# A change to a kernel

A Trainium2 kernel in raw Bass. Each change is traced through the code before it is run; then its result is given, and at the end why.

## The inputs

From the reference program:

~~~python
D_MODEL = 1024
BATCH = 1
SEQ = 256
DEPTH = 2
GRID_W = 64
CTX_LEN = 256
HEAD_DIM = 64
ROPE_THETA = 10000.0
EPS = 1e-6
NEG_INF = -1e30
Q_BLOCK = 128
POOL_GROUPS = 4
POOL_GROUP_DIM = 64
POOL_DIM = POOL_GROUPS * POOL_GROUP_DIM
POOL_WINDOWS = (2, 4, 8, 16)
B_Q_HEADS = 12
B_KV_HEADS = 4
D_IN_EVEN = POOL_DIM + (B_Q_HEADS + 2 * B_KV_HEADS) * HEAD_DIM
D_MIX_EVEN = POOL_DIM + B_Q_HEADS * HEAD_DIM
C_Q_HEADS = 16
C_KV_HEADS = 4
WINDOW = 128
D_IN_ODD = (C_Q_HEADS + 2 * C_KV_HEADS) * HEAD_DIM
D_MIX_ODD = C_Q_HEADS * HEAD_DIM
PEER_HEADS = 8
PEER_NKEYS = 128
PEER_N_EXPERTS = PEER_NKEYS * PEER_NKEYS
PEER_DKEY = 256
PEER_TOPK = 16
PEER_CHUNK = 128
N_EVEN = (DEPTH + 1) // 2
N_ODD = DEPTH // 2
kernel_name = "hybrid_pool_gqa_swa_peer_dit"
_drawn_inputs = setup_inputs
def setup_inputs(seed: int = 0) -> dict:
    key = jax.random.key(seed)
    ks = jax.random.split(key, 24)
    D = D_MODEL
    nrm = jax.random.normal
    f32 = jnp.float32
    return {
        "x": nrm(ks[0], (BATCH, SEQ, D), f32),
        "c": nrm(ks[1], (BATCH, D), f32),
        "ctx": nrm(ks[2], (BATCH, CTX_LEN, D), f32),
        "c_ctx": nrm(ks[3], (D,), f32),
        "ada_w": nrm(ks[4], (DEPTH, D, 6 * D), f32) * (0.5 * D ** -0.5),
        "ada_b": nrm(ks[5], (DEPTH, 6 * D), f32) * 0.02,
        "norm1_g": 1.0 + 0.05 * nrm(ks[6], (DEPTH, D), f32),
        "norm2_g": 1.0 + 0.05 * nrm(ks[7], (DEPTH, D), f32),
        "final_g": 1.0 + 0.05 * nrm(ks[8], (D,), f32),
        "e_w_in": nrm(ks[9], (N_EVEN, D, D_IN_EVEN), f32) * D ** -0.5,
        "e_q_norm_g": 1.0 + 0.05 * nrm(ks[10], (N_EVEN, HEAD_DIM), f32),
        "e_k_norm_g": 1.0 + 0.05 * nrm(ks[11], (N_EVEN, HEAD_DIM), f32),
        "e_pool_w": nrm(ks[12], (N_EVEN, POOL_GROUPS, POOL_GROUP_DIM, POOL_GROUP_DIM), f32) * POOL_GROUP_DIM ** -0.5,
        "e_pool_scale": 1.0 + 0.1 * nrm(ks[13], (N_EVEN, POOL_DIM), f32),
        "e_w_out": nrm(ks[14], (N_EVEN, D_MIX_EVEN, D), f32) * D_MIX_EVEN ** -0.5,
        "o_w_in": nrm(ks[15], (N_ODD, D, D_IN_ODD), f32) * D ** -0.5,
        "o_sink": nrm(ks[16], (N_ODD, C_Q_HEADS), f32) * 0.5,
        "o_w_out": nrm(ks[17], (N_ODD, D_MIX_ODD, D), f32) * D_MIX_ODD ** -0.5,
        "p_w_q": nrm(ks[18], (DEPTH, D, PEER_HEADS * PEER_DKEY), f32) * D ** -0.5,
        "p_keys1": nrm(ks[19], (DEPTH, PEER_NKEYS, PEER_DKEY // 2), f32) * (PEER_DKEY // 2) ** -0.5,
        "p_keys2": nrm(ks[20], (DEPTH, PEER_NKEYS, PEER_DKEY // 2), f32) * (PEER_DKEY // 2) ** -0.5,
        "p_u": nrm(ks[21], (DEPTH, PEER_N_EXPERTS, D), f32) * D ** -0.5,
        "p_v": nrm(ks[22], (DEPTH, PEER_N_EXPERTS, D), f32),
    }
def setup_inputs(seed=0):
    import zlib
    import numpy as np
    out = dict(_drawn_inputs(seed))
    spreads = {}
    factors = {'e_q_norm_g': 3.848, 'e_k_norm_g': 4.708, 'o_sink': 32.169}
    for name, (base, spread) in spreads.items():
        noise = np.random.default_rng([zlib.crc32(name.encode()), seed]).standard_normal(out[name].shape)
        drawn = base * np.exp(spread * noise) if base else spread * noise
        out[name] = jnp.asarray(drawn.astype(out[name].dtype))
    for name, factor in factors.items():
        out[name] = (out[name] * factor).astype(out[name].dtype)
    return out
~~~

## The kernel

This version passes the check below. Parts that the changes do not touch are left out, as marked.

~~~python
from contextlib import ExitStack
import concourse.bass as bass
from concourse import mybir
F32 = mybir.dt.float32
U32 = mybir.dt.uint32
I32 = mybir.dt.int32
ALU = mybir.AluOpType
ACT = mybir.ActivationFunctionType
AX = mybir.AxisListType
P = 128
D = 1024
KC = D // P
DEPTH = 2
LAT, CTX, PART = 0, 1, 2
HD = 64
NKV = 4
QH = (12, 16)
QOFF = (256, 0)
KOFF, VOFF, DIN = 1024, 1280, 1536
CW = 512
WSLOTS = 3
EARLY_ROWS = (3, 5, 7, 10, 12, 14)
# ... lines 23 to 28 stand in the diff
NKEYS = 128
NEXP = NKEYS * NKEYS
NU = NV = 8
STEPS1 = 129
# ... lines 33 to 38 left out
SH1, SC1, G1, SH2, SC2, G2 = range(6)
HALVES = 12
PAIR01 = 9
ORDER = ((2, 3, 0, 1), (0, 1))
def units(l):
    return [(tt, h) for tt in range(2) for h in range(0, QH[l], 2)]
def att_close(l, st, lo, n, between):
    s = [("attA", l, st, lo), ("attA", l, st, lo + 1), ("attM", l, st, lo), ("attM", l, st, lo + 1), ("attR", l, st, lo)]
    for i in range(lo, n):
        s += [("attA", l, st, i + 2)] if i + 2 < n else []
        s += [("attB", l, st, i)]
        s += [("attC", l, st, i - 1)] if i > lo else []
        s += [("attM", l, st, i + 2)] if i + 2 < n else []
        s += [("attR", l, st, i + 1)] if i + 1 < n else []
        s += [("attV", l, st, i - 1)] if i > lo else []
        s += between.get(i, [])
    return s + [("attC", l, st, n - 1), ("attV", l, st, n - 1)]
def att_wide(f, l, st, start, lo, hi):
    for i in range(lo, hi):
        n = start + i - lo
        f.setdefault(n + 3, []).append(("attV", l, st, i))
        f.setdefault(n + 2, []).extend([("attR", l, st, i), ("attB", l, st, i), ("attC", l, st, i)])
        f.setdefault(n + 1, []).append(("attM", l, st, i))
        f.setdefault(n, []).append(("attA", l, st, i))
def choices(l, tile):
    pairs = [(h, h + 1) for h in range(0, PH, 2)]
    return [(0,), (1,)] + pairs[1:] if tile == ORDER[l][0] else pairs
def choice(l, tile, h):
    return ("topk", l, tile, next(heads for heads in choices(l, tile) if h in heads))
def choose(f, l, tile, heads, steps):
    for n, item in zip(steps, [("topk", l, tile, heads, p) for p in range(3)] + [("ixT", l, tile, heads), ("ixD", l, tile, heads)]):
        f.setdefault(n, []).append(item)
def put(f, n, *items):
    f.setdefault(n, []).extend(items)
def out_blocks(f, l, tiles, start):
    for c in range(D // CW):
        put(f, start + 2 * c, ("out", l, tiles, c))
        put(f, start + 2 * c + 1, ("outD", l, tiles, c))
# ... lines 77 to 87 left out
                s += fills.get(n, [])
                n += 1
    return s + [("experts_end", l)]
# ... lines 91 to 102 stand in the diff
    choose(f, l, t, (2, 3), steps)
def front0():
    ctx = (2, 3)
    s = [("prep",), ("ada", 0, 0, 2), ("adaT", 0, 0, 2), ("adaD", 0, 0, 2)]
    s += [("normA", 0, 1, 2), ("normA", 0, 1, 3), ("normB", 0, 1, 2), ("normB", 0, 1, 3)]
    s += [("ada", 0, 2, 2), ("adaT", 0, 2, 2), ("adaD", 0, 2, 2)]
    s += [("hT", 0, 1, ctx), ("in", 0, 2, ctx), ("ada", 0, 4, 2)]
    s += [("rope", 0, t, "k", p) for t in ctx for p in range(2)]
# ... lines 111 to 171 stand in the diff
    choose(f, 0, 1, (4, 5), (93, 94, 96, 97, 98))
    choose(f, 0, 1, (6, 7), (104, 105, 106, 107, 108))
    put(f, 73, ("normA", 1, 1, 2), ("normA", 1, 1, 3))
# ... lines 175 to 181 left out
    for n, c in zip((103, 105, 107), (2, 0, 1)):
        put(f, n, ("in", 1, c, (0,)))
    put(f, 110, ("rope", 1, 0, "qk", 1))
# ... lines 185 to 198 stand in the diff
def fills1():
    first, second = (0,), (1,)
    f = {}
# ... lines 202 to 215 left out
    for heads, n in zip(((6, 7), (0, 1), (2, 3), (4, 5)), (24, 25, 27, 29)):
# ... lines 217 to 224 left out
SCHEDULE = front0() + gather_stages(0, fills0()) + front1() + gather_stages(1, fills1()) + [("normA", 1, 3, 1), ("normB", 1, 3, 1)]
AT = {s: i for i, s in enumerate(SCHEDULE)}
# ... lines 227 to 232 left out
KV1 = ("in", 1, 2, (1,))
# ... lines 234 to 243 left out
        elif k in ("ada", "in", "poolA", "poolB"):
# ... lines 245 to 280 left out
def work_banks():
    banks, before, user, freed = {}, {}, {}, {b: (-1, b) for b in range(4)}
    for n, (name, eng, place, release, count) in enumerate(WORK):
        free = sorted((x for x in range(4) if freed[x][0] <= place), key=lambda x: (name[0] == "ixT" and x < 2, freed[x]))
        b = (0, 1) if count == PAIR01 else tuple(free[:count])
        assert all(x in free for x in b) and len(b) == min(count, 2), name
        banks[name] = b
        before[name] = sorted({user[x] for x in b if x in user}, key=str)
        user.update({x: name for x in b})
        freed.update({x: (release, n) for x in b})
    return banks, before
# ... lines 292 to 297 stand in the diff
def block_order():
# ... lines 299 to 334 stand in the diff
         *[(("wr", s, a), "uv"[a], STEPS1 + 33, STEPS1 + 65) for s in range(WSLOTS) for a in range(2)]]
def gather_rows():
    rows, order, fills, used, last = {}, {}, {}, {}, {}
# ... lines 338 to 341 left out
        order[row, w] = len(rows)
# ... lines 343 to 345 left out
        last[w] = (kind, n)
# ... lines 347 to 361 left out
class Count:
    def __init__(self, sem, names):
        self.sem, self.pos = sem, {n: i + 1 for i, n in enumerate(names)}
    def at(self, *name):
        return self.pos[name]
def program(nc, t):
# ... lines 368 to 370 left out
    with es:
        def sb(name, shape, dt=F32):
            return es.enter_context(nc.sbuf_tensor(name, shape, dt))
        def sem(name):
            return es.enter_context(nc.semaphore(name))
        X = sb("X", [P, 4, D])
        H = sb("H", [P, 4, D])
        HTS = [sb(n, [P, KC, 2 * P]) for n in ("HTL", "HTC")]
        BC = sb("BC", [P, 5, D])
        SCR = sb("SCR", [P, 4096])
        WR = sb("WR", [P, WSLOTS, KC // 2, CW])
        RING = sb("RING", [P, NU + NV, D])
# ... lines 383 to 391 left out
        YT = [[r_.rearrange("p (c n) -> p c n", c=8) for r_ in rows]
              for rows in ((H[:, 0, :], SCR[:, 1024:2048], RING[:, 0, :], H[:, 0, :]), (H[:, 0, :], SCR[:, 3072:4096]))]
        SC = SCR[:, :].rearrange("p (t s n) -> p t s n", t=2, s=16)
        PR = {(0, CTX): SCR[:, 2048:3072], (0, LAT): SCR[:, 0:1024], (1, LAT): SCR[:, 2048:4096]}
        PT = {(0, CTX): SCR[:, 3072:4096], (0, LAT): H[:, 3, :], (1, LAT): H[:, 2:4, :].rearrange("p a b -> p (a b)")}
        PR, PT = [{k: v.rearrange("p (r h n) -> p r h n", h=2, n=256 if k[1] == CTX else 512) for k, v in b.items()} for b in (PR, PT)]
        PM = SCR[:, 0:2048].rearrange("p (i g n) -> p i g n", i=2, g=4)
        PL = [r_.rearrange("p (g n) -> p g n", g=2) for r_ in (H[:, 2, 512:1024], RING[:, 9, 0:512])]
        PR[1, PART], PT[1, PART] = PR[1, LAT], PT[1, LAT]
        YP = SCR[:, 0:1024]
        M1, L1, MN, AL, SN, RN = (SCR[:, 1024 + 16 * k:1040 + 16 * k] for k in range(6))
        P2 = SCR[:, 2048:4096].rearrange("p (h n) -> p h n", h=16)
        PT2 = H[:, 2:4, :].rearrange("p a b -> p (a b)").rearrange("p (h n) -> p h n", h=16)
        CG = H[:, 2, 0:512].rearrange("p (t q c n) -> p t q c n", t=2, q=2, c=2)
# ... lines 406 to 456 left out
        WT = sb("WT", [P, 2, TOPK])
        acc = es.enter_context(nc.psum_tensor("acc", [P, 2, D], F32))
# ... lines 459 to 465 stand in the diff
        consts = sem("consts")
        exp_c, silu_done = sem("exp_c"), sem("silu_done")
        norms = [s[1:] for s in named("normA")]
        sumsq = Count(sem("sumsq"), norms)
        sqrted = Count(sem("sqrted"), norms)
        normed = Count(sem("normed"), [s[1:] for s in named("normB")])
# ... lines 472 to 476 left out
        maxed = Count(sem("maxed"), [s[1:] for s in named("attM", "restM")])
        expd = Count(sem("expd"), [s[1:] for s in named("attM", "restE")])
# ... lines 479 to 486 left out
        dotted, gelud, weighted, vsum, updated = (sem(n) for n in ("dotted", "gelud", "weighted", "vsum", "updated"))
# ... lines 488 to 493 left out
        def evac(name):
            if name in act_count:
                return act_evac, act_count[name]
            if name in dve_count:
                return dve_evac, dve_count[name]
            return expd.sem, expd.at(*name[1:])
        def made(name):
            return product, work[name] + 1
# ... lines 502 to 510 left out
        blk = {n: i for i, n in enumerate(BLOCKS)}
# ... lines 512 to 521 left out
        def emptied(row, step):
            return taken_out(*LAST_IN[next(w for w, e in enumerate(EXTRA) if e[0] == row and e[2] <= step < e[3])])
        def slot_rows(slot):
            if slot < WSLOTS:
                return WR[:, slot, :, :]
# ... lines 527 to 535 stand in the diff
            if name == KV1 + (1,):
                return made(KV1 + ("V",))
            halves = [s + (b,) for s in named("ada", "in", "out") for b in range(2 * s[3] - 1 if s[0] == "ada" else 1)]
# ... lines 539 to 547 left out
            return "attC", l, st, max(i for i, (tt, _) in enumerate(units(l)) if 2 * st + tt in tiles)
# ... lines 549 to 551 left out
            return next(s for s in named("hT") if s[1:3] == (l, which) and tile in s[3])
# ... lines 553 to 559 left out
        def _(sp):
            srcs = {"ada": t["ada_w"], "out": (t["e_w_out"], t["o_w_out"]), "in": (t["e_w_in"], t["o_w_in"]),
                    "score": t["p_w_q"]}
            for i, name in enumerate(BLOCKS):
                slot, _, before = SLOTS[i]
                if i == 2:
                    sp.dma_start(X[:, 2:4, :], ctx_d[0].rearrange("(a p) d -> p a d", p=P)).then_inc(loaded["ctx"], 16)
                if name == ("ada", 0, 4, 2, 0):
                    sp.dma_start(RC[:, :, :, :], t["rope"]).then_inc(loaded["small"], 16)
                    sp.dma_start(GN[:, 0, :], t["e_q_norm_g"].partition_broadcast(P)[:, 0, :]).then_inc(loaded["small"], 16)
                    sp.dma_start(GN[:, 1, :], t["e_k_norm_g"].partition_broadcast(P)[:, 0, :]).then_inc(loaded["small"], 16)
                    sp.dma_start(SK[:, :], t["o_sink"].partition_broadcast(P)[:, 0, :]).then_inc(loaded["small"], 16)
# ... lines 572 to 574 left out
                    with nc.allow_non_contiguous_dma(reason="256 words"):
                        sp.dma_start(PS[:, :], t["e_pool_scale"][0].rearrange("(j p) -> p j", p=P)).then_inc(loaded["small"], 16)
                if name == ("ada", 0, 6, 2, 0):
                    sp.dma_start(PM[:, :, :, :], t["pool_m"]).then_inc(loaded["pm"], 16)
                if name == ("out", 0, (2,), 1, 0):
                    sp.dma_start(X[:, 0:2, :], x_d[0].rearrange("(a p) d -> p a d", p=P)).then_inc(loaded["x"], 16)
# ... lines 581 to 591 stand in the diff
                    sp.wait_ge(vsum, 32 * TOPK)
# ... lines 593 to 598 stand in the diff
                    c, jh = name[2] + jh // 2, jh % 2
                w = srcs[kind][l][0] if kind in ("in", "out") else srcs[kind][l]
                sp.dma_start(slot_rows(slot), w.rearrange("(j p) n -> p j n", p=P)[:, 4 * jh:4 * jh + 4, c * CW:(c + 1) * CW]).then_inc(blk_in[slot], 16)
            sp.wait_ge(*evac(("out", 1, (1,), D // CW - 1)))
            sp.dma_start(G1B, t["final_g"].partition_broadcast(P)).then_inc(final_gain, 16)
            for tile in range(2):
                sp.wait_ge(normed.sem, normed.at(1, 3, tile))
                sp.dma_start(out_d[0, tile * P:tile * P + P, :], H[:, 2 + tile, :]).then_inc(stored, 16)
            sp.wait_ge(stored, 32)
        @block.gpsimd
        def _(pool):
# ... lines 610 to 619 left out
            tables = {"u": t["p_u"].rearrange("l n d -> (l n) d"), "v": t["p_v"].rearrange("l n d -> (l n) d")}
            given = set()
            def opened(w):
                (what, *which), first = EXTRA[w][0], EXTRA[w][2]
                if what == "bc":
                    if first == 0:
# ... lines 626 to 632 stand in the diff
                if what == "h":
                    return evac(("hT", 0, 1, (0, 1), 3))
                if what == "htc":
                    return made(("xin", 0, 3)) if first == 35 else made(("in", 1, 2, (2, 3)))
# ... lines 637 to 643 stand in the diff
                    given.add((n // 512, row))
                    users = [b for b, x in zip(BLOCKS, SLOTS) if x[0] == row_slot(n // 512, row[1])]
                    if users:
                        pool.wait_ge(*block_used(users[-1]))
                if before != -1:
                    pool.wait_ge(*(taken_out(*before) if isinstance(before, tuple) else opened(before)))
# ... lines 650 to 657 left out
            def turned(l, c):
                tile, h = ORDER[l][(c - 32 * l) // PH], c % PH
                pool.wait_ge(*evac(("ixT",) + choice(l, tile, h)[1:]))
# ... lines 661 to 680 left out
        def _(dve):
            last = [None, 0]
# ... lines 683 to 690 left out
            def after():
                dve.wait_ge(*last[0])
            def taken(ins, name):
                op(ins, *evac(name))
            def ready(name):
                dve.wait_ge(*made(name))
# ... lines 697 to 708 left out
            def dots(c, q):
# ... lines 710 to 716 left out
            def update(l, tile):
# ... lines 718 to 720 left out
                if n == 0:
                    dve.wait_ge(*evac(("bc", 0, CTX, G2, 1)))
                elif (l, tile) in ((0, 0), (1, 0)):
                    dve.wait_ge(*evac(("bc", l, LAT, G2, 1)))
                for hf in range(2):
                    cols = slice(512 * hf, 512 * hf + 512)
                    if hf == 1:
                        dve.wait_ge(vsum, (n + 1) * PH * TOPK)
# ... lines 729 to 743 left out
            for s in SCHEDULE:
# ... lines 745 to 798 left out
                elif kind == "normA":
                    _, l, which, tile = s
                    if (l, which) == (0, 1):
                        dve.wait_ge(loaded["x" if tile < 2 else "ctx"], 16)
# ... lines 803 to 821 left out
                elif kind == "rope":
                    _, l, tile, which, part = s
                    st, tt = tile // 2, tile % 2
                    nh = {"qk": 16 if l == 0 else 20, "q": 12 if l == 0 else 16, "k": 4}[which]
                    first = {"qk": QOFF[l], "q": QOFF[l], "k": KOFF}[which]
# ... lines 827 to 839 left out
                    if part == 1 and l == 0:
                        dve.wait_ge(hsqrt.sem, hsqrt.at("rope", l, tile, which, 0))
# ... lines 842 to 961 left out
                elif kind == "outD":
                    _, l, tiles, b = s
                    name = ("out",) + s[1:]
                    dve.wait_ge(*evac(("bc", l, tiles[0] // 2, G1, 1)))
# ... lines 966 to 975 left out
                elif kind == "topk":
                    _, l, tile, heads, part = s
# ... lines 978 to 984 left out
                    if part == 0:
                        dve.wait_ge(*evac(score_of(l, tile, heads[-1])))
# ... lines 987 to 991 left out
                    elif part == 1:
                        for dst, src in ((CA, TV), (CI, TF)):
                            o = 0
                            for r0, nr, ncol in CAND:
                                out = dst[:, hs, o:o + nr * ncol].rearrange("p h (a b) -> p h a b", a=nr)
                                first = src[:, 0, hs, r0:r0 + nr].unsqueeze(3).to_broadcast([P, nh, nr, ncol])
                                second = src[:, 1, hs, 0:ncol].unsqueeze(2).to_broadcast([P, nh, nr, ncol])
# ... lines 999 to 1028 left out
                elif kind == "ixD":
                    _, l, tile, heads = s
                    name = ("ixT", l, tile, heads)
# ... lines 1032 to 1038 left out
                        ready(("xin", l, tile))
# ... lines 1040 to 1052 left out
        def _(act):
            def taken(ins, name):
                ins.then_inc(act_evac, 1)
            def ready(name):
                act.wait_ge(*made(name))
# ... lines 1058 to 1068 left out
            for s in SCHEDULE:
# ... lines 1070 to 1085 left out
                elif kind == "hT":
                    _, l, which, tiles = s
                    st, n = tiles[0] // 2, len(tiles) * P
                    if s == ("hT", 1, 1, (2, 3)):
                        for a in range(2):
                            act.wait_ge(*emptied(("htc", a), 35))
# ... lines 1092 to 1103 left out
                elif kind == "in":
                    _, l, c, tiles = s
                    st = tiles[0] // 2
                    if (l, st) == (0, LAT):
                        act.wait_ge(*evac(("out", 0, (3,), D // CW - 1)))
# ... lines 1109 to 1122 stand in the diff
                        parts = [(QKVL[:, tt, c * CW:(c + 1) * CW], 0, 512)] if st == LAT else \
                            [(UN[:, tt, :], 0, 256), (QNC[:, tt, 0:256], 256, 512)] if c == 0 else \
                            [(QNC[:, tt, 256:768], 0, 512)] if c == 1 else [(KN[l][:, tt, :], 0, 256), (VC[:, tt, :], 256, 512)]
# ... lines 1126 to 1128 left out
                elif kind == "poolA":
# ... lines 1130 to 1132 left out
                    taken(nc.scalar.activation(PL[st][o:o + 64, g // 2, :], bank(s)[o:o + 64, 0:256], ACT.Copy), s)
                elif kind == "poolB":
# ... lines 1135 to 1141 stand in the diff
                                                   scale=PS[o:o + 64, g // 2:g // 2 + 1])
                    taken(ins, s)
                elif kind == "rope" and s[4] == 0:
# ... lines 1145 to 1147 left out
                elif kind == "tqk":
                    _, l, tile, which = s
                    cols = slice(tile % 2 * P, tile % 2 * P + P)
# ... lines 1151 to 1157 stand in the diff
                        dst = HTS[tile // 2][:, 4 * j:4 * j + n, cols] if which == "q" else KTS[l][tile // 2][:, :, (tile % 2) * P:(tile % 2) * P + P]
                        taken(nc.scalar.activation(dst, bank(s + (j,))[:, 0:n * P].rearrange("p (c n) -> p c n", c=n), ACT.Copy), s + (j,))
# ... lines 1160 to 1169 left out
                        ins = nc.scalar.activation(probs(PR, l, st, i)[:, hh, 0:384 if st == PART else None], att_scores(name)[:, hh, :], ACT.Exp,
                                                   bias=m[:, 1, hh:hh + 1], scale=SCALE, accum_out=m[:, 2, hh:hh + 1])
                    ins.then_inc(expd.sem, 1)
# ... lines 1173 to 1179 stand in the diff
                            ready(s + (hh,))
                            taken(nc.scalar.activation(probs(PT, l, st, i)[:, hh, 0:n], bank(s + (hh,))[:, 0:n], ACT.Copy), s + (hh,))
# ... lines 1182 to 1189 left out
                elif kind == "restT":
                    _, a = s
                    if a == 0:
                        act.wait_ge(*emptied(("h", 0), 89))
# ... lines 1194 to 1205 left out
                elif kind == "bc":
# ... lines 1207 to 1210 left out
                    if (l, st, v) == (0, LAT, G1):
                        act.wait_ge(*evac(("out", 0, (3,), D // CW - 1)))
                    if (l, v) == (1, G1):
                        act.wait_ge(*evac(("out", 0, (0, 1), D // CW - 1)))
# ... lines 1215 to 1217 left out
                elif kind == "score":
                    _, l, tiles, heads = s
# ... lines 1220 to 1247 left out
        def _(pe):
            n_work = [0]
            def begin(name):
# ... lines 1251 to 1253 left out
                for b in BEFORE[name]:
                    pe.wait_ge(*evac(b))
# ... lines 1256 to 1258 left out
            def weights(name):
                slot, count, _ = SLOTS[blk[KEPT.get(name[:-1], name[:-1]) + name[-1:]]]
                pe.wait_ge(blk_in[slot], 16 * count)
# ... lines 1262 to 1264 left out
            def vsums(c, q):
                n, h = c // PH, c % PH
                if q == 0:
                    pe.wait_ge(*evac(("wT", c)))
# ... lines 1269 to 1273 left out
                for hf in range(2):
                    for g in range(4):
# ... lines 1276 to 1279 left out
                        if hf == 1:
                            ins.then_inc(vsum, 1)
                        elif (h, q) == (PH - 1, 3):
                            ins.then_inc(half_sum, 1)
            for s in SCHEDULE:
# ... lines 1285 to 1309 left out
                elif kind == "adaT":
                    _, l, k, n = s
                    pe.wait_ge(*evac(("ada", l, k, n)))
                    o = begin(s)
                    for i in range(4):
                        ins = nc.tensor.matmul(o[:, 2 * n * i:2 * n * (i + 1)], MROW[:, named("ada").index(("ada", l, k, n)) % 2, i * P:i * P + P],
                                               SEL[:, 0:2 * n], start=True, stop=True)
# ... lines 1317 to 1329 left out
                elif kind == "in":
                    _, l, c, tiles = s
                    tokens = turned_in(l, 1, tiles[-1])
                    if s == KV1:
                        o = begin(s + ("K",))
                        for jh in range(2):
                            pe.wait_ge(*evac(tokens + (jh,)))
# ... lines 1337 to 1343 left out
                    for jh in range(2):
                        pe.wait_ge(*evac(tokens + (len(tokens[3]) * (jh + 1) - 1,)))
# ... lines 1346 to 1363 left out
                elif kind == "tqk":
# ... lines 1365 to 1368 left out
                    else:
                        pe.wait_ge(roped.sem, roped.at(l, tile, "qk" if (l, tile, "qk") in roped.pos else which))
# ... lines 1371 to 1382 left out
                elif kind == "attA":
# ... lines 1384 to 1387 left out
                    pe.wait_ge(*evac(("tqk", l, tile, "q", 1)))
                    for k_tile in {CTX: (2, 3), LAT: (0, 1, 2, 3), PART: (0, 2, 3)}[st]:
                        pe.wait_ge(*evac(("tqk", l, k_tile, "k", 0)))
                    begin(s)
                    if not wide(l, st, i) and i >= 2:
                        pe.wait_ge(*evac(s[:3] + (i - 2,)))
# ... lines 1394 to 1417 left out
                elif kind == "attC":
# ... lines 1419 to 1422 left out
                    pe.wait_ge(*evac(("attB", l, st, i, 1 if wide(l, st, i) else 0)))
# ... lines 1424 to 1445 left out
                elif kind == "restA":
                    _, a = s
                    begin(s)
                    pe.wait_ge(*evac(("tqk", 1, 1, "k", 0)))
# ... lines 1450 to 1462 left out
                elif kind == "restC":
                    _, a = s
                    pe.wait_ge(*evac(("restB", a, 1)))
# ... lines 1466 to 1472 left out
                elif kind == "restT":
                    _, a = s
                    pe.wait_ge(*evac(("restC", a)))
# ... lines 1476 to 1479 left out
                elif kind == "poolA":
                    _, st, g = s
                    q0 = 64 * (g % 2)
                    pe.wait_ge(loaded["pm"], 16 if st == CTX else 32)
# ... lines 1484 to 1489 left out
                elif kind == "poolB":
# ... lines 1491 to 1493 left out
                    pe.wait_ge(*evac(("poolA", st, g)))
# ... lines 1495 to 1506 left out
                elif kind == "out":
                    _, l, tiles, b = s
                    st = tiles[0] // 2
                    pe.wait_ge(*evac(attended(l, st, tiles)))
                    if l == 0:
                        pe.wait_ge(*evac(("poolB", st, 3)))
# ... lines 1513 to 1522 left out
                elif kind == "score":
                    _, l, tiles, heads = s
# ... lines 1525 to 1527 left out
                    for h in heads if len(tiles) == 1 else ():
                        o = begin(s + ("Q", h))
                        for j in range(KC):
                            if h == heads[0] and j % 4 == 0:
                                pe.wait_ge(*evac(tokens + (j // 4,)))
# ... lines 1533 to 1535 left out
                    for h in heads if len(tiles) == 1 else ():
                        pe.wait_ge(*evac(s + ("Q", h)))
# ... lines 1538 to 1541 left out
                    for h in heads if len(tiles) == 1 else ():
                        pe.wait_ge(*evac(s + ("T", h)))
# ... lines 1544 to 1550 left out
                    for h in heads:
                        o = begin(s + ("Q", h))
                        for half in range(2):
                            cols = slice((2 * (h % 2) + half) * P, (2 * (h % 2) + half + 1) * P)
                            for j in range(KC):
                                if (h, half, j % 4) == (heads[0], 0, 0):
                                    pe.wait_ge(*evac(tokens + (len(tokens[3]) * (j // 4 + 1) - 1,)))
# ... lines 1558 to 1569 left out
                elif kind == "ixT":
                    _, l, tile, heads = s
                    pe.wait_ge(chosen.sem, chosen.at("topk", l, tile, heads))
# ... lines 1573 to 1602 left out
def shape_constants(seq, head_dim):
# ... lines 1604 to 1607 left out
    rope = np.zeros((2, 128, 2, head_dim), np.float32)
# ... lines 1609 to 1624 left out
def kernel(**inputs):
# ... lines 1626 to 1630 left out
    rope, pool_m = shape_constants(256, 64)
# ... lines 1632 to 1639 left out
~~~

## The check

Each version is built for the chip and then run in the instruction-level simulator with its race detector on. The run must end, and the outputs must be finite and agree with the reference within bounds. A version can fail by a data race, a semaphore race, a deadlock, NaN or inf, wrong values, a read of memory that it has not written, or a refusal by the build. The simulator fills memory that was never written with NaN and refuses most reads of bytes that still belong to an earlier tile.

## Change 1, to the kernel above

~~~diff
--- before.py
+++ after.py
@@ -23,6 +23,10 @@
 EARLY_DOTS, EARLY_SUMS = ((3, 4, 5), (6, 7, 8))
 XSLOT = WSLOTS + len(EARLY_ROWS)
 RSLOTS = tuple(range(XSLOT + 1, XSLOT + 9))
+LSLOT, USLOT, VSLOT = (RSLOTS[-1] + n for n in (1, 2, 3))
+HOMES = {("in", 0, 1, (2,)): (LSLOT, USLOT), ("ada", 1, 2, 1): (0, 1), ("ada", 1, 3, 1): (2, 3), ("ada", 0, 8, 2): (6, 7, 8, VSLOT),
+         ("ada", 0, 10, 2): (4, 5, LSLOT, USLOT), ("ada", 1, 0, 2): (3, 4, 5, USLOT),
+         ("out", 0, (2,), 0): (VSLOT, 6), ("out", 0, (2,), 1): (7, 8), ("score", 0, (2,), (0,)): (0, 1), ("score", 0, (2,), (2, 3)): (2, LSLOT)}
 EPS = 1e-6
 PH = 8
 TOPK = 16
@@ -91,12 +95,15 @@
 def first_choice(l, tiles, then=()):
     t = ORDER[l][0]
     heads = choices(l, t)[0]
-    s = [("score", l, tiles, heads), ("xin", l, t), *[("topk", l, t, heads, p) for p in range(3)]]
-    s += [("score", l, tiles, (1,)), ("topk", l, t, (1,), 0), ("topk", l, t, (1,), 1)]
+    first = [("topk", l, t, heads, p) for p in range(3)]
+    s = [("score", l, tiles, heads), ("xin", l, t), *first[0:2]]
+    s += [("score", l, tiles, (1,)), first[2]]
+    s += [("topk", l, t, (1,), 0), ("topk", l, t, (1,), 1)]
     return s + [("score", l, tiles, (2, 3)), *then]
 def next_choices(f, l, t, steps):
-    put(f, 0, ("ixT", l, t, (0,)))
-    put(f, 1, ("ixD", l, t, (0,)))
+    heads = choices(l, t)
+    put(f, 0, ("ixT", l, t, heads[0]))
+    put(f, 1, ("ixD", l, t, heads[0]))
     put(f, 0, ("topk", l, t, (1,), 2))
     put(f, 1, ("ixT", l, t, (1,)))
     put(f, 2, ("ixD", l, t, (1,)))
@@ -111,61 +118,60 @@
     s += [("in", 0, 0, ctx), ("adaT", 0, 4, 2), ("adaD", 0, 4, 2), ("ada", 0, 6, 2)]
     s += [("poolA", CTX, 0), ("poolA", CTX, 1), ("tqk", 0, 2, "k"), ("tqk", 0, 3, "k"), ("poolA", CTX, 2), ("poolA", CTX, 3)]
     s += [("in", 0, 1, (2,)), ("rope", 0, 2, "q", 0), ("rope", 0, 2, "q", 1), ("in", 0, 1, (3,)), ("adaT", 0, 6, 2), ("adaD", 0, 6, 2)]
-    s += [("poolB", CTX, g) for g in range(4)]
-    s += [("tqk", 0, 2, "q")]
-    s += att_close(0, CTX, 0, 12, {0: [("rope", 0, 3, "q", 0)], 1: [("rope", 0, 3, "q", 1), ("ada", 0, 8, 2)], 2: [("tqk", 0, 3, "q")],
-                                   3: [("adaT", 0, 8, 2)], 4: [("adaD", 0, 8, 2)], 5: [("bc", 0, CTX, G1)]})
-    s += [("out", 0, (2,), 0), ("outD", 0, (2,), 0), ("out", 0, (2,), 1), ("ada", 1, 0, 2), ("outD", 0, (2,), 1), ("normA", 0, 2, 2), ("normB", 0, 2, 2),
+    s += [("poolB", CTX, g) for g in range(4)] + [("tqk", 0, 2, "q"), ("ada", 1, 2, 1)]
+    s += att_close(0, CTX, 0, 12, {0: [("rope", 0, 3, "q", 0), ("ada", 1, 3, 1), ("adaT", 1, 2, 1)], 1: [("rope", 0, 3, "q", 1), ("adaD", 1, 2, 1)],
+                                   2: [("tqk", 0, 3, "q"), ("adaT", 1, 3, 1), ("ada", 0, 8, 2)], 3: [("adaD", 1, 3, 1), ("adaT", 0, 8, 2)],
+                                   4: [("adaD", 0, 8, 2)], 5: [("bc", 0, CTX, G1), ("ada", 0, 10, 2)], 7: [("adaT", 0, 10, 2)], 8: [("adaD", 0, 10, 2)]})
+    s += [("out", 0, (2,), 0), ("outD", 0, (2,), 0), ("out", 0, (2,), 1), ("outD", 0, (2,), 1), ("normA", 0, 2, 2), ("ada", 1, 0, 2), ("normB", 0, 2, 2),
           ("adaT", 1, 0, 2), ("hT", 0, 2, (2,)), ("adaD", 1, 0, 2)]
-    s += [("score", 0, (2,), (0,)), ("xin", 0, 2), *[("topk", 0, 2, (0,), p) for p in range(3)]]
-    s += [("score", 0, (2,), (1,)), ("ada", 0, 10, 2), ("topk", 0, 2, (1,), 0), ("topk", 0, 2, (1,), 1)]
-    return s + [("adaT", 0, 10, 2), ("adaD", 0, 10, 2)]
+    return s + first_choice(0, (2,))
 def fills0():
     ctx, lat = (2, 3), (0, 1)
     f = {}
-    put(f, 0, ("out", 0, (3,), 0), ("outD", 0, (3,), 0), ("out", 0, (3,), 1))
-    next_choices(f, 0, 2, (3, 4, 5, 6, 7))
-    put(f, 1, ("outD", 0, (3,), 1), ("normA", 0, 2, 3))
-    put(f, 2, ("normB", 0, 2, 3), ("hT", 0, 2, (3,)), ("score", 0, ctx, (2, 3)))
-    put(f, 3, ("score", 0, (3,), (0, 1)))
-    put(f, 4, ("score", 0, ctx, (4, 5)))
-    put(f, 4, ("ada", 1, 2, 1), ("adaT", 1, 2, 1), ("adaD", 1, 2, 1))
-    put(f, 5, ("score", 0, ctx, (6, 7)))
-    put(f, 5, ("ada", 1, 3, 1))
-    put(f, 6, ("adaT", 1, 3, 1), ("adaD", 1, 3, 1))
-    put(f, 6, ("bc", 0, CTX, G2))
-    choose(f, 0, 2, (4, 5), (8, 9, 10, 11, 12))
-    choose(f, 0, 2, (6, 7), (13, 14, 15, 16, 17))
-    choose(f, 0, 3, (0, 1), (18, 19, 20, 21, 22))
-    choose(f, 0, 3, (2, 3), (23, 24, 25, 26, 27))
-    choose(f, 0, 3, (4, 5), (28, 30, 32, 33, 34))
+    next_choices(f, 0, 2, (3, 4, 6, 7, 8))
+    put(f, 0, ("out", 0, (3,), 0))
+    put(f, 1, ("out", 0, (3,), 1))
+    put(f, 2, ("outD", 0, (3,), 0), ("outD", 0, (3,), 1))
+    put(f, 3, ("normA", 0, 2, 3))
+    put(f, 4, ("normB", 0, 2, 3), ("hT", 0, 2, (3,)))
+    put(f, 5, ("score", 0, (3,), (0, 1)))
+    put(f, 6, ("score", 0, (3,), (2, 3)))
+    put(f, 8, ("score", 0, ctx, (4, 5)))
+    put(f, 12, ("score", 0, ctx, (6, 7)))
+    put(f, 9, ("bc", 0, CTX, G2))
+    choose(f, 0, 2, (4, 5), (9, 10, 11, 12, 13))
+    choose(f, 0, 2, (6, 7), (14, 15, 16, 17, 18))
+    choose(f, 0, 3, (0, 1), (19, 20, 21, 22, 23))
+    choose(f, 0, 3, (2, 3), (24, 25, 26, 27, 28))
+    choose(f, 0, 3, (4, 5), (29, 31, 32, 33, 34))
     choose(f, 0, 3, (6, 7), (36, 38, 39, 40, 41))
-    put(f, 4, ("normA", 0, 1, 0), ("normA", 0, 1, 1))
-    put(f, 5, ("normB", 0, 1, 0), ("normB", 0, 1, 1))
-    put(f, 6, ("hT", 0, 1, lat))
-    put(f, 6, ("tables",))
-    for n, c in zip((7, 9, 12), (2, 0, 1)):
+    late = 3
+    put(f, 5, ("normA", 0, 1, 0), ("normA", 0, 1, 1))
+    put(f, 6, ("normB", 0, 1, 0), ("normB", 0, 1, 1))
+    put(f, 7, ("hT", 0, 1, lat))
+    put(f, 8, ("tables",))
+    for n, c in zip((10, 14, 16), (2, 0, 1)):
         put(f, n, ("in", 0, c, lat))
     for tile, n in zip(lat, (14, 19)):
         for part in range(3):
-            put(f, n + part, ("rope", 0, tile, "qk", part))
+            put(f, late + n + part, ("rope", 0, tile, "qk", part))
     for g in range(4):
-        put(f, 20 + g, ("poolA", LAT, g))
-        put(f, 24 + g, ("poolB", LAT, g))
-    put(f, 23, ("tqk", 0, 0, "q"), ("tqk", 0, 0, "k"))
-    put(f, 25, ("tqk", 0, 1, "q"), ("tqk", 0, 1, "k"))
-    put(f, 27, ("bc", 0, LAT, G1))
-    att_wide(f, 0, LAT, 28, 0, 12)
-    out_blocks(f, 0, lat, 43)
-    put(f, 48, ("normA", 0, 2, 0), ("normA", 0, 2, 1))
-    put(f, 49, ("normB", 0, 2, 0), ("normB", 0, 2, 1))
-    put(f, 50, ("hT", 0, 2, lat))
-    for h, n in zip(range(0, PH, 2), (51, 54, 58, 62)):
+        put(f, late + 20 + g, ("poolA", LAT, g))
+        put(f, late + 24 + g, ("poolB", LAT, g))
+    put(f, late + 23, ("tqk", 0, 0, "q"), ("tqk", 0, 0, "k"))
+    put(f, late + 25, ("tqk", 0, 1, "q"), ("tqk", 0, 1, "k"))
+    put(f, late + 27, ("bc", 0, LAT, G1))
+    att_wide(f, 0, LAT, late + 28, 0, 12)
+    out_blocks(f, 0, lat, late + 43)
+    put(f, late + 48, ("normA", 0, 2, 0), ("normA", 0, 2, 1))
+    put(f, late + 49, ("normB", 0, 2, 0), ("normB", 0, 2, 1))
+    put(f, late + 50, ("hT", 0, 2, lat))
+    for h, n in zip(range(0, PH, 2), (54, 57, 61, 65)):
         put(f, n, ("score", 0, lat, (h, h + 1)))
     put(f, 60, ("bc", 0, LAT, G2))
-    choose(f, 0, 0, (0, 1), (53, 54, 55, 56, 57))
-    choose(f, 0, 0, (2, 3), (58, 59, 60, 61, 62))
-    choose(f, 0, 0, (4, 5), (66, 68, 70, 71, 72))
+    choose(f, 0, 0, (0, 1), (56, 57, 58, 59, 60))
+    choose(f, 0, 0, (2, 3), (61, 62, 63, 64, 65))
+    choose(f, 0, 0, (4, 5), (67, 68, 70, 71, 72))
     choose(f, 0, 0, (6, 7), (74, 76, 78, 79, 80))
     choose(f, 0, 1, (0, 1), (81, 82, 83, 84, 85))
     choose(f, 0, 1, (2, 3), (87, 88, 89, 90, 91))
@@ -185,14 +191,15 @@
     put(f, 111, ("rope", 1, 0, "qk", 2))
     put(f, 113, ("tqk", 1, 0, "q"), ("tqk", 1, 0, "k"))
     att_wide(f, 1, PART, 114, 0, 8)
-    put(f, 127, ("mask", 1), ("ada", 1, 4, 2))
+    put(f, 127, ("mask", 1))
     return f
 def front1():
     first, second = (0,), (1,)
-    s = [("normA", 1, 1, 1), ("adaT", 1, 4, 2), ("mask", 0), ("normB", 1, 1, 1), ("hT", 1, 1, second),
-         ("adaD", 1, 4, 2), ("in", 1, 2, second), ("rope", 1, 1, "k", 1), ("rope", 1, 1, "k", 2), ("bc", 1, LAT, G1), ("tqk", 1, 1, "k")]
-    s += [("restA", 0), ("restM", 0), ("restE", 0), ("restA", 1), ("restM", 1), ("inV",), ("restB", 0), ("restE", 1), ("restS", 0), ("restB", 1)]
-    s += [("restS", 1), ("restC", 0), ("restY", 0), ("restC", 1), ("restT", 0), ("ada", 1, 6, 2), ("restY", 1), ("restT", 1)]
+    s = [("normA", 1, 1, 1), ("mask", 0), ("normB", 1, 1, 1), ("hT", 1, 1, second),
+         ("in", 1, 2, second), ("rope", 1, 1, "k", 1), ("rope", 1, 1, "k", 2), ("tqk", 1, 1, "k")]
+    s += [("restA", 0), ("restM", 0), ("restE", 0), ("restA", 1), ("restM", 1), ("inV",), ("restB", 0), ("restE", 1), ("ada", 1, 4, 2),
+          ("restS", 0), ("restB", 1), ("restS", 1), ("restC", 0), ("restY", 0), ("restC", 1), ("adaT", 1, 4, 2), ("restT", 0), ("adaD", 1, 4, 2),
+          ("ada", 1, 6, 2), ("restY", 1), ("restT", 1), ("bc", 1, LAT, G1)]
     s += [("out", 1, first, 0), ("adaT", 1, 6, 2), ("outD", 1, first, 0), ("out", 1, first, 1), ("adaD", 1, 6, 2), ("outD", 1, first, 1),
           ("normA", 1, 2, 0), ("ada", 1, 8, 2), ("normB", 1, 2, 0), ("hT", 1, 2, first), ("adaT", 1, 8, 2), ("adaD", 1, 8, 2)]
     return s + first_choice(1, first, [("ada", 1, 10, 2), ("adaT", 1, 10, 2)])
@@ -292,6 +299,7 @@
 BANKS, BEFORE = work_banks()
 KEPT = {("in", 0, 1, (3,)): ("in", 0, 1, (2,)), ("out", 0, (3,), 0): ("out", 0, (2,), 0), ("out", 0, (3,), 1): ("out", 0, (2,), 1),
         ("score", 0, (2,), (1,)): ("score", 0, (2,), (0,)), ("score", 0, (3,), (0, 1)): ("score", 0, (2,), (0,)),
+        ("score", 0, (3,), (2, 3)): ("score", 0, (2,), (2, 3)),
         ("score", 1, (0,), (1,)): ("score", 1, (0,), (0,)), ("score", 1, (1,), (6, 7)): ("score", 1, (0,), (6, 7)),
         ("in", 1, 2, (0,)): ("in", 1, 2, (2, 3))}
 LAST_USE = {first: last for last, first in KEPT.items()}
@@ -299,36 +307,40 @@
     o = []
     for s in SCHEDULE:
         if s[0] in ("ada", "in", "out", "score") and s not in KEPT:
-            o += [s + (jh,) for jh in range(2 * s[3] if s[0] == "ada" else 2)]
+            n = o.index(("ada", 1, 0, 2, 0)) if s[:3] == ("score", 0, (2,)) else len(o)
+            o[n:n] = [s + (jh,) for jh in range(2 * s[3] if s[0] == "ada" else 2)]
     return o
 BLOCKS = block_order()
 def block_slots():
-    end = AT["ada", 1, 4, 2]
+    end = AT[KV1]
     sums = [AT["experts", l, ORDER[l][0], 1, 0] for l in range(DEPTH)]
     dots = [AT["experts", l, ORDER[l][0], 0, 0] for l in range(DEPTH)]
-    slots, users, idle = [], {}, {s: (-1, s) for s in range(XSLOT + 1)}
+    turned = AT["hT", 0, 1, (0, 1)]
+    slots, users, idle = [], {}, {s: (-1, s) for s in (*range(XSLOT + 1), LSLOT, USLOT, VSLOT)}
     idle.update({s: (AT["experts_end", 0], s) for s in RSLOTS})
     for i, name in enumerate(BLOCKS):
         at, last = AT[name[:-1]], AT[LAST_USE.get(name[:-1], name[:-1])]
-        free = [*range(WSLOTS if last < sums[0] or at >= end else 2)] + [XSLOT] * (at >= end)
-        free += EARLY_DOTS if last < dots[0] else ()
-        free += EARLY_SUMS if last < sums[0] else ()
+        free = [*range(WSLOTS if last < turned or at >= end else 2)] + [XSLOT] * (at >= end)
+        free += [*EARLY_DOTS] + [USLOT] * (at > AT["in", 0, 1, (3,)]) if last < dots[0] else []
+        free += [*EARLY_SUMS, VSLOT] if last < sums[0] else []
+        free += [LSLOT] if last < turned else []
         free += RSLOTS[:4] if AT["experts_end", 0] < at and last < dots[1] and name[:3] != ("ada", 1, 10) else ()
         free += RSLOTS[4:] if AT["experts_end", 0] < at and last < sums[1] else ()
-        slot = min(free, key=lambda s: idle[s] if s != 2 or at < end else max(idle[s], (AT["ada", 1, 4, 2], -1)))
+        slot = HOMES[name[:-1]][name[-1]] if name[:-1] in HOMES else min(free, key=lambda s: idle[s] if s != 2 or at < end else max(idle[s], (end, -1)))
+        assert idle[slot][0] < at, name
         idle[slot] = (last, i)
         u = users.setdefault(slot, [])
         slots.append((slot, len(u) + 1, u[-1] if u else None))
         u.append(name)
     return slots
 def row_slot(l, r):
-    return next((s for s in ((WSLOTS + EARLY_ROWS.index(x) for x in EARLY_ROWS if x <= r < x + 2) if l == 0 else
-                             (RSLOTS[r // 2],))), None)
+    early = {1: USLOT, 8: VSLOT, **{x: WSLOTS + n for n, x in enumerate(EARLY_ROWS)}}
+    return next((early[x] for x in (r, r - 1) if x in early), None) if l == 0 else RSLOTS[r // 2]
 SLOTS = block_slots()
-EXTRA = [(("bc", 1), "u", 0, 5), (("bc", 2), "u", 0, 5), (("h", 0), "v", 4, 22),
-         (("wr", 2, 0), "v", 6, 123), (("wr", 2, 1), "v", 6, 123), (("h", 3), "v", 8, 27),
+EXTRA = [(("bc", 1), "u", 0, 5), (("bc", 2), "u", 0, 5), (("h", 0), "v", 5, 25),
+         (("wr", 2, 0), "v", 8, 123), (("wr", 2, 1), "v", 8, 123), (("h", 3), "v", 9, 30),
          (("htc", 0), "v", 35, 75), (("htc", 1), "v", 35, 75),
-         (("h", 1), "u", 45, 111), (("h", 0), "u", 50, 78), (("bc", 0), "u", 49, 101), (("bc", 1), "u", 49, 101), (("bc", 2), "u", 49, 101),
+         (("h", 1), "u", 48, 111), (("h", 0), "u", 53, 78), (("bc", 0), "u", 53, 101), (("bc", 1), "u", 53, 101), (("bc", 2), "u", 53, 101),
          (("x", 2), "v", 78, STEPS1 + 65), (("x", 3), "v", 78, STEPS1 + 65), (("htc", 0), "u", 84, 127), (("htc", 1), "u", 84, 127),
          (("h", 0), "u", 89, 128), (("h", 0), "u", STEPS1, STEPS1 + 65),
          (("bc", 1), "v", STEPS1 + 20, STEPS1 + 65), (("bc", 2), "v", STEPS1 + 20, STEPS1 + 65), (("bc", 4), "v", STEPS1 + 20, STEPS1 + 65), (("h", 1), "u", STEPS1 + 20, STEPS1 + 65),
@@ -459,7 +471,7 @@
         wk = es.enter_context(nc.psum_tensor("wk", [P, 4, 512], F32))
         loaded = {n: sem("ld_" + n) for n in ("rows", "keys", "x", "ctx", "small", "pm")}
         final_gain = sem("final_gain")
-        blk_in = [sem(f"blk{i}") for i in range(RSLOTS[-1] + 1)]
+        blk_in = [sem(f"blk{i}") for i in range(VSLOT + 1)]
         first_half = sem("first_half")
         product = sem("product")
         act_evac, dve_evac = sem("act_evac"), sem("dve_evac")
@@ -527,9 +539,9 @@
             if slot in RSLOTS:
                 r = 2 * RSLOTS.index(slot)
                 return RING[:, r:r + 2, :].rearrange("p a b -> p (a b)").rearrange("p (k n) -> p k n", k=KC // 2)
-            if slot == XSLOT:
-                return HTS[CTX][:, :, :].rearrange("p k n -> p (k n)").rearrange("p (k n) -> p k n", k=KC // 2)
-            r = EARLY_ROWS[slot - WSLOTS]
+            if slot in (XSLOT, LSLOT):
+                return HTS[CTX if slot == XSLOT else LAT][:, :, :].rearrange("p k n -> p (k n)").rearrange("p (k n) -> p k n", k=KC // 2)
+            r = 1 if slot == USLOT else 8 if slot == VSLOT else EARLY_ROWS[slot - WSLOTS]
             return RING[:, r:r + 2, :].rearrange("p a b -> p (a b)").rearrange("p (k n) -> p k n", k=KC // 2)
         def block_used(name):
             name = LAST_USE.get(name[:-1], name[:-1]) + name[-1:]
@@ -581,11 +593,13 @@
                 if name == ("out", 0, (0, 1), 0, 0):
                     sp.wait_ge(scores_used.sem, scores_used.at(*choice(0, 2, 7)))
                     sp.dma_start(PM[:, :, :, :], t["pool_m"]).then_inc(loaded["pm"], 16)
+                if name == KV1 + (0,):
+                    sp.wait_ge(vsum, 32 * TOPK - 8)
                 if before:
                     sp.wait_ge(*block_used(before))
-                    if slot == 2 and AT[before[:-1]] < AT["ada", 1, 4, 2] <= AT[name[:-1]]:
+                    if slot == 2 and AT[before[:-1]] < AT[KV1] <= AT[name[:-1]]:
                         for a in range(2):
-                            sp.wait_ge(*emptied(("wr", 2, a), 6))
+                            sp.wait_ge(*emptied(("wr", 2, a), 8))
                 elif slot in RSLOTS[:4]:
                     sp.wait_ge(dotted, 32 * TOPK)
                 elif slot in RSLOTS:
@@ -593,6 +607,9 @@
                 elif slot == XSLOT:
                     for a in range(2):
                         sp.wait_ge(*emptied(("htc", a), 84))
+                elif slot == USLOT:
+                    sp.wait_ge(*evac(("tqk", 0, 3, "k", 0)))
+                    sp.wait_ge(*evac(("poolA", CTX, 3)))
                 kind, l, jh = name[0], name[1], name[-1]
                 c = name[3] if kind == "out" else name[3][0] // 2 if kind == "score" else name[2]
                 if kind == "ada":
@@ -626,7 +643,7 @@
                         return evac(("tqk", 0, 3, "q", 1))
                     return evac(("out", 0, (0, 1), 1)) if first < STEPS1 else made(("attC", 1, LAT, 15))
                 if what == "h" and which[0] == 0:
-                    return (made(("out", 0, (3,), 1)) if first == 4 else made(("out", 0, (0, 1), 1)) if first == 50 else
+                    return (made(("out", 0, (3,), 1)) if first == 5 else made(("out", 0, (0, 1), 1)) if first == 53 else
                             evac(("tqk", 1, 3, "k", 0)) if first == 89 else made(("out", 1, (0,), 1)))
                 if what == "h" and which[0] == 1:
                     return made(("attA", 0, LAT, 11)) if first < STEPS1 else made(("attA", 1, LAT, 15))
@@ -637,7 +654,7 @@
                 if what == "x":
                     return normed.sem, normed.at(1, 1, 3)
                 return block_used([b for b, s in zip(BLOCKS, SLOTS) if s[0] == which[0] and
-                                   (first > STEPS1 or AT[b[:-1]] < AT["experts", 0, ORDER[0][0], 1, 0])][-1])
+                                   (first > STEPS1 or AT[b[:-1]] < AT["hT", 0, 1, (0, 1)])][-1])
             def gather(kind, n, rows):
                 row, _, before = ROWS[kind, n]
                 if row[0] == "ring" and (n // 512, row) not in given:
@@ -1109,14 +1126,14 @@
                     elif (l, st) == (1, LAT):
                         act.wait_ge(*evac(("out", 0, (0, 1), D // CW - 1)))
                     if s == ("in", 1, 2, (2, 3)):
-                        act.wait_ge(*emptied(("h", 0), 50))
+                        act.wait_ge(*emptied(("h", 0), 53))
                     if s == KV1:
                         ready(s + ("K",))
                         taken(nc.scalar.activation(QKVL[:, 1, KOFF:KOFF + 256], bank(s + ("K",))[:, 0:256], ACT.Copy), s + ("K",))
                         continue
                     elif (c, tiles[0]) == (2, 0):
                         for a in range(1 - l, 3):
-                            act.wait_ge(*emptied(("bc", a), 49 * l))
+                            act.wait_ge(*emptied(("bc", a), 53 * l))
                     ready(s)
                     for a, tile in enumerate(tiles):
                         tt = tile % 2
@@ -1135,7 +1152,7 @@
                     _, st, g = s
                     o = 64 * (g % 2)
                     if (st, g) == (LAT, 0):
-                        act.wait_ge(*emptied(("h", 0), 4))
+                        act.wait_ge(*emptied(("h", 0), 5))
                     ready(s)
                     for tt in range(2):
                         ins = nc.scalar.activation(YT[0][2 * st + tt][o:o + 64, g // 2, :], bank(s)[o:o + 64, tt * P:tt * P + P], ACT.Copy,
@@ -1151,7 +1168,7 @@
                     if (l, tile // 2) == (1, CTX):
                         act.wait_ge(updated, 8)
                     elif s == ("tqk", 1, 0, "k"):
-                        act.wait_ge(*emptied(("h", 1), 45))
+                        act.wait_ge(*emptied(("h", 1), 48))
                     for j in range(2 if which == "q" else 1):
                         ready(s + (j,))
                         n = min(4, QH[l] // 2 - 4 * j) if which == "q" else NKV
@@ -1173,7 +1190,7 @@
                 elif kind == "attB":
                     _, l, st, i = s
                     if (l, st, i) == (0, LAT, 0):
-                        act.wait_ge(*emptied(("h", 3), 8))
+                        act.wait_ge(*emptied(("h", 3), 9))
                     if wide(l, st, i):
                         n = 384 if st == PART else 512
                         for hh in range(2):
~~~

### Trace

1. Hunks in order.
- Constants: `LSLOT, USLOT, VSLOT` and the pinning table `HOMES`.
- `first_choice`, `next_choices`: topk, score and ixT items reordered.
- `front0`/`fills0`: `ada 1 2`, `1 3` and `0 10` move into the context attention; latent work moves about 3 steps later.
- `fills1`/`front1`: `ada 1 4` moves after the rest attention.
- `KEPT`: score (3,),(2,3) reuses weights. `block_order`: layer 0 score blocks of tile 2 go before `ada 1 0`.
- `block_slots`, `row_slot`: new slots and bounds; `EXTRA` steps shift.
- `blk_in`: 21 semaphores. `slot_rows`: LSLOT in HTS[LAT], USLOT at RING row 1, VSLOT at RING row 8.
- SP: a `vsum` wait, and two waits for USLOT's first use.
- `opened`, `emptied`: step numbers follow `EXTRA`.

2. Slot numbers. WSLOTS = 3 and `EARLY_ROWS` has 6 entries, so XSLOT = 9, RSLOTS = 10..17, LSLOT = 18, USLOT = 19, VSLOT = 20. `range(VSLOT + 1)` covers 0..20, so each slot has a semaphore.

3. Bytes. A slot is KC//2 × CW = 4 × 512 = 2048 elements, that is two RING rows of 1024. The closing line of `slot_rows` is `r = 1 if slot == USLOT else 8 if slot == VSLOT else EARLY_ROWS[slot - WSLOTS]`, returning `RING[:, r:r + 2, :]`. `EARLY_ROWS = (3, 5, 7, 10, 12, 14)` lies outside the diff. Slot 3 is rows 3-4, slot 4 rows 5-6, slot 5 rows 7-8, slot 6 rows 10-11, slot 7 rows 12-13, slot 8 rows 14-15. USLOT is rows 1-2. VSLOT is rows 8-9. Slot 5 and VSLOT therefore share row 8. Question: does time keep them apart?

4. The allocator, run by hand. `idle` starts at (-1, s) for 0..9, 18, 19 and 20. For early blocks `free` is 0-2, 3-5, 6-8, 20 and 18; USLOT needs `at > AT["in", 0, 1, (3,)]`.
- Blocks 0-3, `ada 0 0 2`: slots 0, 1, 2, 3.
- Blocks 4-7, `ada 0 2 2`: slots 4, 5, 6, 7.
- Blocks 8-9, `in 0 2`: slot 8, then 18, the least still at -1.
- Block 10, `("ada", 0, 4, 2, 0)`: slot 20, the last at -1.
So VSLOT is first used by block 10, with `before` None. Slot 5 holds block 5, `ada 0 2 2` jh 1. Nothing in `block_slots` relates 5 to 20: `idle` and `users` are keyed by slot number.

5. SP for block 10. `if before:` is false. The following branches test RSLOTS, XSLOT and USLOT; VSLOT matches none, so this chain gives no wait. Blocks 4 to 9 have no earlier user either, and the printed special cases put only DMAs there (lines 572-574 are left out). The DMA into rows 8-9 is thus issued behind the DMA into rows 7-8, both on SP. The Trainium skill's DMA page says two DMAs on one queue or engine are not ordered in their writes, and that ordering comes from the completion semaphore. Row 8 is written by both with no such wait shown.

6. The reader. PE `weights(name)` waits `blk_in[5]` and streams rows 7-8 for `ada 0 2 2`. It waits on its own slot's count, while block 10's load increments `blk_in[20]`. Nothing printed makes block 10's DMA wait for that matmul to finish. So a write against a read of row 8 is also open.

7. Does a later pair stand without lines 572-574? `HOMES` places `("ada", 0, 8, 2)` block 3 in VSLOT, `("ada", 0, 10, 2)` block 1 in slot 5, `("out", 0, (2,), 0)` block 0 in VSLOT and `("ada", 1, 0, 2)` block 2 in slot 5. The `ada 0 10` load into slot 5 has as `before` the previous slot 5 user, an `ada 0 6` block (block 16 in the hand run: blocks 11-15 take 0, 1, 2, 3, 4). That is not `ada 0 8`, whose row 8 weights PE reads in attention step 2. Likewise `ada 1 0` waits for `ada 0 10` (step 5), not for `out`. The `out` block is kept for `("out", 0, (3,), 0)` in gather fill 0, since `KEPT` extends its use. Row 8 of the `out` weights can be overwritten before both of its reads. The overlap recurs, and here values would be wrong as well.

8. `row_slot`. For r = 8 the order `(r, r - 1)` gives `early[8]` = VSLOT, so a gather into row 8 waits for VSLOT's last block only; slot 5's claim on row 8, served by the old rule 7 <= 8 < 9, is dropped. The same confusion reaches `row_slot`.

9. VSLOT row 9 against `PL[CTX] = RING[:, 9, 0:512]`. ACT writes PL at poolA after `ready(s)`. The product count comes after the earlier `ada 0 4` matmuls in PE order, and the PSUM page says matmuls complete in program order, so block 10's weights are read before poolA overwrites row 9. Next, `ada 0 8` block 3 in VSLOT has `before` = `ada 0 4` block 0, used before poolA CTX. PE reads PL in `poolB` later than that. SP must have passed USLOT's `evac(("poolA", CTX, 3))` for `("in", 0, 1, (2,), 1)`, which precedes it, but no printed wait covers `poolB`'s read. A second row of VSLOT is therefore doubtful too.

10. USLOT: the first user waits `tqk 0 3 k` and `poolA CTX 3`, both scheduled before `in 0 1 (2,)`; no cycle there. LSLOT's blocks are bounded by `last < turned` with turned = AT["hT", 0, 1, (0, 1)], the writer of HTS[LAT], whose ACT write follows those matmuls through product.

11. Build refusals: `assert idle[slot][0] < at`. Slots 0 and 1 for `ada 1 2` were last used at `ada 0 4`; 2 and 3 for `ada 1 3` at `ada 0 4` and `in 0 0`; 6, 7, 8 and 20 for `ada 0 8` at `ada 0 6` or earlier; LSLOT for `ada 0 10` at `in 0 1 (3,)`. All hold. The score blocks inserted before `ada 1 0` take 0, 1, 2 and LSLOT, last used by `ada 1 2`, `ada 1 3` and `ada 0 10`; these hold. Other asserts sit over `WORK` entries left out.

12. SP's `vsum >= 32 * TOPK - 8` before KV1 sits in the layer 1 front, long after the first loads, and cannot be the first failure.

13. Weighing. The shared row 8 of slots 5 and 20 is written by unordered DMAs in the first dozen blocks and recurs at `ada 0 8`, `ada 0 10`, `out` and `ada 1 0`. It precedes any wrong output and is open on every schedule. The forecast is that the race detector reports unordered accesses on RING row 8; wrong values would be the consequence rather than the first failure.

Verdict before the run: it fails with a data race (chance of passing: 3 in 100).

### Result

The version failed with a data race.

~~~text
RaceCondition: Single-core race (core 0)
WRITE(RING) without proper synchronization with prior op WRITE(RING) that updates blk5 to 16, but this WRITE only waited on blk5 >= 0. Both are SDMA packets (numbered per (queue, engine) ring, over the whole run, in the order their producers registered them): prior is packets on HWDGE queue of SP (qSPDynamicHW) engines 0,1,2,3,4,5,6,7,8,9,10,11,12,13,14,15 (#6 on engine 0); current is packets on HWDGE queue of SP (qSPDynamicHW) engines 0,1,2,3,4,5,6,7,8,9,10,11,12,13,14,15 (#18 on engine 0): same ring (engine 0), but no packet from #6 up to (not including) #18 carries DMB or WB, and a bit on t [cut]
Prior Instruction I-58 :  SP DMACopy out=[dt.float32@RING_set+7168:[[16384, 128], [512, 4], [1, 512]]] in=[dt.float32@in_ada_w_set+3146752:[[6144, 128], [786432, 4], [1, 512]]] queue=qSPDynamicHW mode=Copy oob_is_err=True cce_op=AluOpType.bypass single_packet=False ant_dge_precooked=True  update:S[blk5]+=16
Current Instruction I-70 :  SP DMACopy out=[dt.float32@RING_set+8192:[[16384, 128], [512, 4], [1, 512]]] in=[dt.float32@in_ada_w_set+2048:[[6144, 128], [786432, 4], [1, 512]]] queue=qSPDynamicHW mode=Copy oob_is_err=True cce_op=AluOpType.bypass single_packet=False ant_dge_precooked=True  update:S[blk20]+=16
~~~

## Trying a fix

Steps 3 to 5 found this. The printed offset +7168 is the prior write, rows 7-8 on blk5; +8192 is the current write, rows 8-9 on blk20. The message is cut. Since rows 1-15 cannot hold eight two-row slots, VSLOT needs other bytes; X[:, 0:2, :] is likely idle until x loads.

~~~diff
--- before.py
+++ after.py
@@ -323,5 +323,5 @@
         free = [*range(WSLOTS if last < turned or at >= end else 2)] + [XSLOT] * (at >= end)
         free += [*EARLY_DOTS] + [USLOT] * (at > AT["in", 0, 1, (3,)]) if last < dots[0] else []
-        free += [*EARLY_SUMS, VSLOT] if last < sums[0] else []
+        free += [*EARLY_SUMS] if last < sums[0] else []
         free += [LSLOT] if last < turned else []
         free += RSLOTS[:4] if AT["experts_end", 0] < at and last < dots[1] and name[:3] != ("ada", 1, 10) else ()
@@ -335,5 +335,5 @@
     return slots
 def row_slot(l, r):
-    early = {1: USLOT, 8: VSLOT, **{x: WSLOTS + n for n, x in enumerate(EARLY_ROWS)}}
+    early = {1: USLOT, **{x: WSLOTS + n for n, x in enumerate(EARLY_ROWS)}}
     return next((early[x] for x in (r, r - 1) if x in early), None) if l == 0 else RSLOTS[r // 2]
 SLOTS = block_slots()
@@ -542,5 +542,7 @@
             if slot in (XSLOT, LSLOT):
                 return HTS[CTX if slot == XSLOT else LAT][:, :, :].rearrange("p k n -> p (k n)").rearrange("p (k n) -> p k n", k=KC // 2)
-            r = 1 if slot == USLOT else 8 if slot == VSLOT else EARLY_ROWS[slot - WSLOTS]
+            if slot == VSLOT:
+                return X[:, 0:2, :].rearrange("p a b -> p (a b)").rearrange("p (k n) -> p k n", k=KC // 2)
+            r = 1 if slot == USLOT else EARLY_ROWS[slot - WSLOTS]
             return RING[:, r:r + 2, :].rearrange("p a b -> p (a b)").rearrange("p (k n) -> p k n", k=KC // 2)
         def block_used(name):
@@ -589,5 +591,6 @@
                 if name == ("ada", 0, 6, 2, 0):
                     sp.dma_start(PM[:, :, :, :], t["pool_m"]).then_inc(loaded["pm"], 16)
-                if name == ("out", 0, (2,), 1, 0):
+                if name == ("score", 0, (2, 3), (4, 5), 0):
+                    sp.wait_ge(*block_used(("out", 0, (2,), 0, 0)))
                     sp.dma_start(X[:, 0:2, :], x_d[0].rearrange("(a p) d -> p a d", p=P)).then_inc(loaded["x"], 16)
                 if name == ("out", 0, (0, 1), 0, 0):
~~~

Slot 5 alone owns rows 7-8, and `row_slot` gives row 8 back to it. VSLOT keeps its two homes, and x overwrites them only after the kept `out` block is used in fill 0, ahead of `normA` in fill 5. SP has by then issued every block that PE needs earlier, so no cycle is seen. The main risks are an early use of X in a left-out line and a fault elsewhere in the large change. Chance of passing: 66 in 100.

The patched version passed the check.

The run confirms that no reported hazard remains once VSLOT leaves the ring; the patched version was not run on a chip. The patch cures the fault. That X's columns were idle early was a guess at left-out lines. It gives up VSLOT as a slot of free choice, so block 10 waits for slot 0, and it loads x later. "Slot 5 alone owns rows 7-8" is false: `RSLOTS` also cover them, after `experts_end`.

## Why change 1 failed

The deciding rule is the DMA skill page's: one queue does not order the writes of two DMAs; a completion semaphore does. Before the change, of the weight slots, only the RSLOTS overlapped slot 5's rows 7-8, and `block_slots` gives those out only after layer 0's `experts_end`. A chip is exposed too: row 8 may hold either block's weights, and PE waits on its own slot's count (not run).

The trace in hindsight. Steps 3 to 5 decided it: the row overlap, the hand allocation that put block 10 in slot 20, and the missing wait. One reason in step 10 is false, without effect on the forecast: `last < turned` filters only `free`, and the LSLOT blocks pinned by `HOMES` skip it. The schedule keeps them early, since the last of them, kept for `("score", 0, (3,), (2, 3))`, is used in fill 6 and `("hT", 0, 1, lat)` is in fill 7. Step 1 misreads two hunks, also without effect: `ada 1 4` leaves the end of `fills0`, not `fills1`, and goes into the rest attention, between `restE 1` and `restS 0`, not after it; and `next_choices` keeps its items in their old order. The result settles step 5's doubt: the left-out lines 572-574 add no ordering for this pair. Step 6's write against read and step 7's later overlaps follow from the same alias and were not reached (not run). Step 9's second doubt, PL in row 9 under VSLOT, was not tested alone; in the patched version VSLOT lies in X, so that overlap is absent. Step 11 left the asserts over unseen `WORK` entries open; the patched version, which keeps the reordered schedule, built and passed.

To carry over. When a change adds a numbered buffer slot mapped onto rows of an existing ring, expand every slot to its full row span and look for overlaps, because an allocator keyed by slot number inserts no wait between aliased slots. DMAs from the SP queue, as here, need a completion-semaphore wait between such writes, made for example by SP itself or by a consumer whose count SP then waits for.
